# A change to a kernel

A Trainium2 kernel in Tile for eight cores. Each change is traced through the code before it is run; then its result is given, and at the end why.

## The inputs

From the reference program:

~~~python
D_MODEL = 1024
BATCH = 1
SEQ = 1024
DEPTH = 1
HEAD_DIM = 64
ATTN_HEADS = 8
ATTN_KV_HEADS = 2
ATTN_GROUP = ATTN_HEADS // ATTN_KV_HEADS
WINDOW = 128
ATTN_WIDTH = ATTN_HEADS * HEAD_DIM
ATTN_KV_WIDTH = ATTN_KV_HEADS * HEAD_DIM
RET_HEADS = 4
RET_HEAD_DIM = 128
RET_WIDTH = RET_HEADS * RET_HEAD_DIM
RET_CHUNK = 128
PEER_HEADS = 8
PEER_N_KEYS = 128
PEER_N_EXPERTS = PEER_N_KEYS * PEER_N_KEYS
PEER_QUERY_DIM = 256
PEER_HALF_DIM = PEER_QUERY_DIM // 2
PEER_TOPK = 16
PEER_BLOCK = 128
DEEPNORM_ALPHA = (2 * DEPTH) ** 0.25
DEEPNORM_BETA = (8 * DEPTH) ** -0.25
LN_EPS = 1e-5
GN_EPS = 1e-5
IN_SPLITS = (ATTN_WIDTH, ATTN_KV_WIDTH, ATTN_KV_WIDTH, RET_WIDTH, RET_WIDTH, RET_WIDTH, RET_WIDTH, D_MODEL, D_MODEL)
IN_WIDTH = sum(IN_SPLITS)
V_COLUMN_GROUPS = (2, 5)
kernel_name = "hybrid_swa_retention_peer_deepnorm"
_drawn_inputs = setup_float32
def setup_float32(seed: int = 0) -> dict:
    key = jax.random.key(0)
    ks = jax.random.split(key, 16)
    f32 = jnp.float32
    def normal(k, shape, scale):
        return jax.random.normal(k, shape, f32) * scale
    col_scale = np.concatenate([np.full((w,), DEEPNORM_BETA if i in V_COLUMN_GROUPS else 1.0, np.float32)
                                for i, w in enumerate(IN_SPLITS)])
    return {
        "x": normal(ks[0], (BATCH, SEQ, D_MODEL), 1.0),
        "w_in": normal(ks[1], (DEPTH, D_MODEL, IN_WIDTH), D_MODEL ** -0.5) * jnp.asarray(col_scale),
        "attn_sinks": normal(ks[2], (DEPTH, ATTN_HEADS), 0.5),
        "ret_gn_gain": 1.0 + normal(ks[3], (DEPTH, RET_WIDTH), 0.02),
        "w_attn_branch": normal(ks[4], (DEPTH, ATTN_WIDTH, D_MODEL), DEEPNORM_BETA * ATTN_WIDTH ** -0.5),
        "w_ret_branch": normal(ks[5], (DEPTH, RET_WIDTH, D_MODEL), DEEPNORM_BETA * RET_WIDTH ** -0.5),
        "w_out": normal(ks[6], (DEPTH, D_MODEL, D_MODEL), DEEPNORM_BETA * D_MODEL ** -0.5),
        "ln_mix_gain": 1.0 + normal(ks[7], (DEPTH, D_MODEL), 0.02),
        "ln_mix_bias": normal(ks[8], (DEPTH, D_MODEL), 0.02),
        "w_peer_query": normal(ks[9], (DEPTH, D_MODEL, PEER_HEADS * PEER_QUERY_DIM), D_MODEL ** -0.5),
        "peer_sub_keys": normal(ks[10], (DEPTH, 2, PEER_N_KEYS, PEER_HALF_DIM), PEER_HALF_DIM ** -0.5),
        "peer_down": normal(ks[11], (DEPTH, PEER_N_EXPERTS, D_MODEL), D_MODEL ** -0.5),
        "peer_up": normal(ks[12], (DEPTH, PEER_N_EXPERTS, D_MODEL), DEEPNORM_BETA),
        "ln_ffn_gain": 1.0 + normal(ks[13], (DEPTH, D_MODEL), 0.02),
        "ln_ffn_bias": normal(ks[14], (DEPTH, D_MODEL), 0.02),
    }
def setup_float32(seed=0):
    import zlib
    import numpy as np
    out = dict(_drawn_inputs(seed))
    spreads = {}
    factors = {'attn_sinks': 4.683, 'ret_gn_gain': 5.16, 'ln_ffn_gain': 2.741, 'ln_ffn_bias': 2.873}
    for name, (base, spread) in spreads.items():
        noise = np.random.default_rng([zlib.crc32(name.encode()), seed]).standard_normal(out[name].shape)
        drawn = base * np.exp(spread * noise) if base else spread * noise
        out[name] = __import__('jax').numpy.asarray(drawn.astype(out[name].dtype))
    for name, factor in factors.items():
        out[name] = (out[name] * factor).astype(out[name].dtype)
    return out
def setup_inputs():
    return {k: jnp.asarray(v).astype(jnp.bfloat16) for k, v in setup_float32(0).items()}
~~~

## The kernel

This version passes the check below. Parts that the changes do not touch are left out, as marked.

~~~python
import contextlib
import ml_dtypes
import numpy as np
import concourse.bass as bass
import concourse.tile as tile
from concourse import mybir
AF = mybir.ActivationFunctionType
ALU = mybir.AluOpType
AX = mybir.AxisListType
BF = mybir.dt.bfloat16
FH = mybir.dt.float16
F32 = mybir.dt.float32
U32 = mybir.dt.uint32
GRP = [list(range(8))]
ALPHA = 2.0 ** 0.25
EPS = 1e-5
def input_shard_spec():
    full = ("core_a", "core_b", "hbm")
    return {
        "peer_up": (None, full, None),
    }
def _tables():
# ... lines 23 to 44 left out
    sel = np.zeros((128, 24), np.float16)
# ... lines 46 to 49 left out
def kernel(tc, ins, outs):
# ... lines 51 to 62 left out
    NH = 3
    NC = 8 - NH
# ... lines 65 to 68 left out
    V, S, G, T, D = nc.vector, nc.scalar, nc.gpsimd, nc.tensor, nc.sync
    with tc.sbuf_pool(name="c", bufs=1) as gp, \
         tc.tile_pool(name="dr", bufs=1, space=bass.MemoryType.DRAM) as dp, \
# ... lines 72 to 75 left out
        def ps(dt=F32, shape=(128, 512)):
            return pq.tile(list(shape), dt, name="ps", tag="ps", bufs=8)
        ident = gp.tile([128, 128], BF, name="ident")
        S.dma_start(out=ident[:], in_=t_id[:, :])
        xall = cp.tile([128, 8, 1024], BF, name="xall", tag="w16")
        D.dma_start(out=xall[:, 0, :], in_=x_d[0, 0:128, :])
        winA = cp.tile([128, 8, 288], BF, name="winA")
# ... lines 83 to 85 left out
        xp = cp.tile([128, 1024], BF, name="xp", tag="xp")
        D.dma_start(out=xp[:], in_=x_d[0, bass.ds(prev * 128, 128), :])
        wkv = cp.tile([128, 8, 256], BF, name="wkv")
        D.dma_start(out=wkv[:], in_=win[:, :, 512:768])
        winB = cp.tile([128, 8, 320], BF, name="winB", tag="wB")
        D.dma_start(out=winB[:], in_=win[:, :, bass.ds(pid * 320 + 2304, 320)])
        identh = gp.tile([128, 128], FH, name="identh")
        D.dma_start(out=identh[:], in_=t_idh[:, :])
        tab3 = cp.tile([128, 3, 512], FH, name="tab3")
        D.dma_start(out=tab3[:], in_=t_tab[:, :, :, :].rearrange("p a h t -> p a (h t)"))
        nd = cp.tile([128, 256], BF, name="nd")
        D.dma_start(out=nd[:], in_=t_nd[bass.ds(pid, 1), :, :].rearrange("a p f -> (a p) f"))
        wts = cp.tile([128, 7, 4], FH, name="wts")
        D.dma_start(out=wts[:].rearrange("p m h -> p (m h)"), in_=t_w[bass.ds(pid, 1), :, :].rearrange("a p f -> (a p) f"))
        sink = cp.tile([128, 8], BF, name="sink")
        D.dma_start(out=sink[:], in_=ins["attn_sinks"][0:1, :].to_broadcast([128, 8]))
        gng = cp.tile([128, 512], BF, name="gng")
        D.dma_start(out=gng[:], in_=ins["ret_gn_gain"][0:1, :].to_broadcast([128, 512]))
        xc = cp.tile([128, 1024], BF, name="xc")
        D.dma_start(out=xc[:], in_=x_d[0, bass.ds(pid * 128, 128), :])
        lgr = cp.tile([16, 128], BF, name="lgr")
        D.dma_start(out=lgr[0:8, :], in_=ins["ln_mix_gain"][0].rearrange("(k p) -> k p", p=128))
        D.dma_start(out=lgr[8:16, :], in_=ins["ln_mix_bias"][0].rearrange("(k p) -> k p", p=128))
        sub = cp.tile([128, 2, 128], BF, name="sub")
        D.dma_start(out=sub[:], in_=ins["peer_sub_keys"][0].rearrange("a n d -> n a d"))
        wab = cp.tile([128, 4, 1024], BF, name="wab")
        D.dma_start(out=wab[:], in_=ins["w_attn_branch"][0].rearrange("(k p) n -> p k n", p=128))
        mhalf = gp.tile([128, 8], F32, name="mhalf")
        V.memset(mhalf[:], -0.5)
        hsA = cp.tile([128, 8, 288], FH, name="hsA")
        hsB = cp.tile([128, 8, 320], FH, name="hsB")
        hA = cp.tile([128, 8, 288], FH, name="hA")
        hB = cp.tile([128, 8, 320], FH, name="hB")
        ckv = cp.tile([128, 512], BF, name="ckv")
        ckva = cp.tile([128, 8, 512], BF, name="ckva")
        x1T = gp.tile([128, 8, 128], FH, name="x1T")
        x1A = gp.tile([128, 8, 8, 128], FH, name="x1A")
        with tc.collective(replica_groups=GRP, shared_outs=[hA[:], hB[:], ckva[:], x1A[:]], sems=4) as cc:
            xT = cp.tile([128, 8, 1024], BF, name="xT", tag="xT16")
            def tx(b):
                pt = ps(BF, (128, 8, 128))
                for k in range(8):
                    T.transpose(pt[:, k, :], xall[:, b, k * 128:(k + 1) * 128], ident[:])
                V.tensor_copy(xT[:, :, b * 128:(b + 1) * 128], pt[:])
            def mm_b(b, eng):
                p = ps()
                for k in range(8):
                    T.matmul(p[:, :320], xT[:, k, b * 128:(b + 1) * 128], winB[:, k, :], start=(k == 0), stop=(k == 7))
                eng(hsB[:, b, :], p[:, :320])
# ... lines 135 to 146 left out
            wrb = cp.tile([128, 4, 1024], BF, name="wrb")
# ... lines 148 to 151 left out
            idS = cp.tile([128, 8, 128], BF, name="idS")
            for h in range(8):
                V.tensor_scalar(idS[:, h, :], ident[:], 2.0 ** (-(h + 1)), None, op0=ALU.mult)
            nsk = cp.tile([128, 8], F32, name="nsk")
            V.tensor_scalar(nsk[:], sink[:], -1.0, None, op0=ALU.mult)
            xpT = cp.tile([128, 8, 128], BF, name="xpT")
# ... lines 158 to 162 left out
            kaT = cp.tile([128, 256], FH, name="kaT")
            vp = cp.tile([128, 128], FH, name="vp")
# ... lines 165 to 175 left out
            lgc = cp.tile([128, 16], F32, name="lgc")
            skT = gp.tile([128, 2, 128], BF, name="skT")
# ... lines 178 to 180 left out
            qv = cp.tile([128, 4, 2, 64], FH, name="qv")
            V.tensor_copy(qv[:], fa[:, 0:512].rearrange("p (g m d) -> p m g d", g=2, m=4))
            kdec = cp.tile([128, 512], FH, name="kdec")
# ... lines 184 to 189 left out
            qaT = cp.tile([128, 4, 128], FH, name="qaT")
# ... lines 191 to 198 left out
            wo = cp.tile([128, 8, 1024], BF, name="wo", tag="w16")
# ... lines 200 to 203 left out
            mx = cp.tile([128, 8], F32, name="mx")
            nmx = cp.tile([128, 8], F32, name="nmx")
            pr = cp.tile([128, 8, 256], FH, name="pr")
            sums = cp.tile([128, 8], F32, name="sums")
# ... lines 208 to 222 left out
            for hp in range(4):
# ... lines 224 to 230 left out
                if hp == 0:
                    qrT = cp.tile([128, 4, 128], FH, name="qrT")
                    V.tensor_scalar(qrT[:], pt[:, 0:4, :], 128.0 ** -0.5, None, op0=ALU.mult)
                    krT = cp.tile([128, 4, 128], FH, name="krT")
                    V.tensor_copy(krT[:], pt[:, 4:8, :])
            qrD = cp.tile([128, 4, 128], FH, name="qrD")
# ... lines 237 to 241 left out
            rP = cp.tile([128, 4, 128], FH, name="rP")
# ... lines 243 to 247 left out
            prT = cp.tile([128, 16, 128], FH, name="prT")
# ... lines 249 to 261 left out
            lng = cp.tile([128, 1024], BF, name="lng")
            D.dma_start(out=lng[:], in_=ins["ln_mix_gain"][0:1, :].to_broadcast([128, 1024]))
            lnb = cp.tile([128, 1024], BF, name="lnb")
            D.dma_start(out=lnb[:], in_=ins["ln_mix_bias"][0:1, :].to_broadcast([128, 1024]))
            wq = gp.tile([128, 8, 2048], BF, name="wq", tag="w32")
            for k in range(8):
                D.dma_start(out=wq[:, k, :], in_=ins["w_peer_query"][0, k * 128:(k + 1) * 128, :])
            for hd in range(8):
                kv = hd // 4
                for s in range(2):
                    va = vp[:, kv * 64:(kv + 1) * 64] if s == 0 else fa[:, 640 + kv * 64:640 + (kv + 1) * 64]
                    T.matmul(pav[:, hd * 64:(hd + 1) * 64], prT[:, hd * 2 + s, :], va, start=(s == 0), stop=(s == 1))
            esk = cp.tile([128, 8], F32, name="esk")
            V.tensor_tensor(esk[:], nmx[:], nsk[:], op=ALU.subtract)
            S.activation(esk[:], esk[:], AF.Exp)
            V.tensor_tensor(sums[:], sums[:], esk[:], op=ALU.add)
            rsum = cp.tile([128, 8], F32, name="rsum")
            V.reciprocal(rsum[:], sums[:])
            attn = cp.tile([128, 8, 64], FH, name="attn")
            V.tensor_tensor(attn[:], pav[:].rearrange("p (h d) -> p h d", h=8),
                            rsum[:].unsqueeze(2).to_broadcast([128, 8, 64]), op=ALU.mult)
            pro = ps()
            for h in range(4):
                hs = slice(h * 128, (h + 1) * 128)
                T.matmul(pro[:, hs], rP[:, h, :], vr[:, hs], start=True, stop=False)
                for m in range(7):
                    T.matmul(pro[:, hs], qrD[:, h, :], ckv4[:, m, :, h], start=False, stop=(m == 6))
            aT = cp.tile([128, 8, 128], FH, name="aT")
# ... lines 290 to 294 left out
            st = cp.tile([128, 4, 6], F32, name="st")
            mv = cp.tile([128, 4, 2], F32, name="mv")
# ... lines 297 to 300 left out
            rstd = cp.tile([128, 4], F32, name="rstd")
            V.tensor_scalar(rstd[:], mv[:, :, 1], EPS, None, op0=ALU.add)
            G.tensor_tensor(rstd[:], rstd[:], mhalf[:, 0:4], op=ALU.pow)
            tg = cp.tile([128, 512], FH, name="tg")
            S.activation(tg[:], fb[:, 0:512], AF.Tanh, scale=0.5)
            gsil = cp.tile([128, 512], F32, name="gsil")
            V.scalar_tensor_tensor(gsil[:], tg[:], 1.0, fb[:, 0:512], op0=ALU.add, op1=ALU.mult)
            V.scalar_tensor_tensor(gsil[:], gsil[:], 0.5, gng[:], op0=ALU.mult, op1=ALU.mult)
            tab = cp.tile([128, 2, 1024], F32, name="tab")
# ... lines 310 to 313 left out
            rn = cp.tile([128, 512], F32, name="rn")
            ret = cp.tile([128, 512], FH, name="ret")
# ... lines 316 to 329 left out
            mg = cp.tile([128, 1024], FH, name="mg")
            mgT = cp.tile([128, 8, 128], FH, name="mgT")
            for hf in range(2):
                fs = slice(hf * 512, (hf + 1) * 512)
                V.scalar_tensor_tensor(ta[:, fs], ta[:, fs], 1.0, pa[hf][:], op0=ALU.add, op1=ALU.mult)
            pb = [ps(), ps()]
            for hf in range(2):
                for c in range(4):
                    T.matmul(pb[hf][:], aT[:, 4 + c, :], wrb[:, c, hf * 512:(hf + 1) * 512], start=(c == 0), stop=(c == 3))
            for hf in range(2):
                fs = slice(hf * 512, (hf + 1) * 512)
                V.scalar_tensor_tensor(tb[:, fs], tb[:, fs], 1.0, pb[hf][:], op0=ALU.add, op1=ALU.mult)
                V.tensor_tensor(mg[:, fs], ta[:, fs], tb[:, fs], op=ALU.add)
                p = ps(FH, (128, 8, 128))
                for c in range(4):
                    T.transpose(p[:, c, :], mg[:, (hf * 4 + c) * 128:(hf * 4 + c + 1) * 128], identh[:])
                S.copy(mgT[:, hf * 4:hf * 4 + 4, :], p[:, 0:4, :])
            pz = [ps(), ps()]
            for kh in range(2):
# ... lines 349 to 351 left out
            z1 = cp.tile([128, 1024], F32, name="z1", tag="wB")
            s6 = cp.tile([128, 2, 6], F32, name="s6")
            for hf in range(2):
                fs = slice(hf * 512, (hf + 1) * 512)
                V.scalar_tensor_tensor(z1[:, fs], xc[:, fs], ALPHA, pz[hf][:], op0=ALU.mult, op1=ALU.add)
                V.bn_stats(s6[:, hf, :], z1[:, fs])
            m2 = cp.tile([128, 2], F32, name="m2")
            V.bn_aggr(m2[:], s6[:])
            r1 = cp.tile([128, 1], F32, name="r1")
            V.tensor_scalar(r1[:], m2[:, 1:2], EPS, None, op0=ALU.add)
            G.tensor_tensor(r1[:], r1[:], mhalf[:, 0:1], op=ALU.pow)
            nb = cp.tile([128, 1], F32, name="nb")
            V.scalar_tensor_tensor(nb[:], m2[:, 0:1], -1.0, r1[:], op0=ALU.mult, op1=ALU.mult)
            x1n = cp.tile([128, 1024], FH, name="x1n")
            S.activation(x1n[:, 512:1024], z1[:, 512:1024], AF.Identity, scale=r1[:], bias=nb[:])
            V.tensor_scalar(x1n[:, 0:512], z1[:, 0:512], m2[:, 0:1], r1[:], op0=ALU.subtract, op1=ALU.mult)
            for o in range(2):
# ... lines 369 to 371 left out
                for c in range(4):
                    k = o * 4 + c
                    if c < 3:
                        V.tensor_scalar(x1T[:, k, :], p[:, c, :], lgc[:, k:k + 1], lgc[:, 8 + k:9 + k], op0=ALU.mult, op1=ALU.add)
                    else:
                        S.activation(x1T[:, k, :], p[:, c, :], AF.Identity, scale=lgc[:, k:k + 1], bias=lgc[:, 8 + k:9 + k])
            cc.remote_dma_broadcast_einops(x1A[:], x1T[:], remote_sem=cc.sems[3], repeat="R p k t -> S p R k t")
            cc.wait_inc(cc.sems[3], 16, acquire=[x1A[:]])
        x1h = gp.tile([128, 1024], FH, name="x1h")
        G.tensor_tensor(x1h[:], x1n[:], lng[:], op=ALU.mult)
        G.tensor_tensor(x1h[:], x1h[:], lnb[:], op=ALU.add)
        io = gp.tile([128, 128, 16], FH, name="io")
        blk = gp.tile([128, 128], F32, name="blk")
        gb2 = gp.tile([128, 2, 128], BF, name="gb2")
        sel = gp.tile([128, 24], FH, name="sel")
        x1p = gp.tile([128, 8, 128], FH, name="x1p")
        pk3 = gp.tile([128, 3, 8, 16], FH, name="pk3")
        pT = gp.tile([128, 3, 128], FH, name="pT")
        x1d = dp.tile([128, 1024], FH, name="x1d")
        ed = dp.tile([128, 8, 16], U32, name="ed")
        gd = dp.tile([128, 8, 16], F32, name="gd")
        es1.close()
        p2 = es.enter_context(tc.sbuf_pool(name="p2", bufs=1, reuse_waits="tile"))
        pp = es.enter_context(tc.psum_pool(name="pp", bufs=1))
        def ps1(dt=F32, shape=(128, 512)):
            return pp.tile(list(shape), dt, name="ps1", tag="ps1", bufs=4)
        def ps2(dt=F32, shape=(128, 1024)):
            return pp.tile(list(shape), dt, name="ps2", tag="ps2", bufs=2)
        act = p2.tile([128, 16, NC, 128], FH, name="act")
        uw = p2.tile([128, 16, 1024], BF, name="uw")
        grv = [p2.tile([128, 8, 256], FH, name="grv%d" % c) for c in range(8)]
        yrv = [p2.tile([128, 8, 128], BF, name="yrv%d" % c, tag="yrv", bufs=8) for c in range(8)]
        orv = [t[:, :, 0:128].bitcast(BF) for t in grv]
        es3 = contextlib.ExitStack()
        p3 = es3.enter_context(tc.sbuf_pool(name="p3", bufs=1, reuse_waits="tile"))
        dsrc = ins["peer_down"][0].rearrange("(i j) d -> j i d", j=128)
        dst = []
        def load_down(q):
            t = p3.tile([128, 2, 1024], BF, name="dst%d" % q, tag="dst", bufs=4)
            D.dma_start(out=t[:], in_=dsrc[:, bass.ds(pid * 16 + q * 2, 2), :])
            dst.append(t)
        gate0 = p3.tile([128, 2, 1024], BF, name="gate0", tag="dst", bufs=4)
        V.tensor_copy(gate0[0:1, 0, 0:1], x1T[0:1, 7, 0:1])
        D.dma_start(out=gate0[:], in_=dsrc[:, bass.ds(pid * 16, 2), :])
        dst.append(gate0)
        for q in range(1, 4):
            load_down(q)
        qT = p3.tile([128, 16, 128], FH, name="qT")
        hs_ = p3.tile([128, 16, 128], F32, name="hs_", tag="hs")
        def query(g):
            p = ps1()
            for j in range(4):
                for k in range(8):
                    T.matmul(p[:, j * 128:(j + 1) * 128], wq[:, k, (g * 4 + j) * 128:(g * 4 + j + 1) * 128], x1T[:, k, :],
                             start=(k == 0), stop=(k == 7))
            S.copy(qT[:, g * 4:g * 4 + 4, :], p[:].rearrange("p (a t) -> p a t", a=4))
        def score(g):
            p = ps1()
            for j in range(4):
                T.matmul(p[:, j * 128:(j + 1) * 128], qT[:, g * 4 + j, :], skT[:, j % 2, :], start=True, stop=True)
            S.copy(hs_[:, g * 4:g * 4 + 4, :], p[:].rearrange("p (a t) -> p a t", a=4))
        query(0)
        query(1)
        score(0)
        query(2)
        score(1)
        query(3)
        score(2)
        score(3)
        dwT = gp.tile([128, 16, 8, 128], BF, name="dwT", tag="w32")
        def trans(i):
            p = ps1(BF, (128, 8, 128))
            for k in range(8):
                T.transpose(p[:, k, :], dst[i // 2][:, i % 2, k * 128:(k + 1) * 128], ident[:])
            S.copy(dwT[:, i, :, :], p[:])
            if i % 2 and i // 2 + 4 < 8:
                load_down(i // 2 + 4)
        def down(i):
            p = ps2()
            for hf in range(2):
                for k in range(8):
                    T.matmul(p[:, hf * 512:hf * 512 + 64 * NC], dwT[:, i, k, :], x1A[:, hf * 4:(hf + 1) * 4, k, 0:16 * NC],
                             start=(k == 0), stop=(k == 7))
            for hf in range(2):
                S.activation(act[:, i].rearrange("p c (r t) -> p r c t", r=8)[:, hf * 4:hf * 4 + 4],
                             p[:, hf * 512:hf * 512 + 64 * NC].rearrange("p (r c t) -> p r c t", r=4, c=NC), AF.Gelu)
        hv = p3.tile([128, 16, 16], F32, name="hv")
        hi = p3.tile([128, 16, 16], U32, name="hi")
        for sg in range(16):
            row = hs_[:, sg, :]
            V.max(hv[:, sg, 0:8], row)
            V.max_index(hi[:, sg, 0:8], hv[:, sg, 0:8], row)
            V.match_replace(row, hv[:, sg, 0:8], row, -3e38)
            V.max(hv[:, sg, 8:16], row)
            V.max_index(hi[:, sg, 8:16], hv[:, sg, 8:16], row)
        cand = p3.tile([128, 8, 112], F32, name="cand")
        hv4 = hv[:].rearrange("p (h a) s -> p h a s", a=2)
        V.tensor_tensor(cand[:, :, 0:64].rearrange("p h (a b) -> p h a b", a=4),
                        hv4[:, :, 0, 0:4].unsqueeze(3).to_broadcast([128, 8, 4, 16]),
                        hv4[:, :, 1, :].unsqueeze(2).to_broadcast([128, 8, 4, 16]), op=ALU.add)
        V.tensor_tensor(cand[:, :, 64:112].rearrange("p h (a b) -> p h a b", a=12),
                        hv4[:, :, 0, 4:16].unsqueeze(3).to_broadcast([128, 8, 12, 4]),
                        hv4[:, :, 1, 0:4].unsqueeze(2).to_broadcast([128, 8, 12, 4]), op=ALU.add)
        for i in range(8):
            trans(i)
        D.dma_start(out=x1d[:], in_=x1h[:])
        D.dma_start(out=x1p[:], in_=x1d[:].flatten().rearrange("(c p f) -> p c f", c=8, p=128))
        D.dma_start(out=io[:].rearrange("p a b -> p (a b)"), in_=t_io[0:1, :].to_broadcast([128, 2048]))
        D.dma_start(out=sel[:], in_=t_sel[:, :])
        D.dma_start(out=blk[:], in_=t_blk[:, :])
        for a, nm in ((0, "ln_ffn_gain"), (1, "ln_ffn_bias")):
            D.dma_start(out=gb2[:, a, :], in_=ins[nm][0].rearrange("(q f) -> q f", q=8).unsqueeze(0).to_broadcast([16, 8, 128]))
        usrc = ins["peer_up"][0].rearrange("(i j) d -> j i d", j=128)
        for b4 in range(4):
            D.dma_start(out=uw[:, b4 * 4:(b4 + 1) * 4, :], in_=usrc[:, b4 * 4:(b4 + 1) * 4, :])
        for i in range(6):
            down(i)
            trans(8 + i)
        tv = p3.tile([128, 8, 16], F32, name="tv")
        ti = p3.tile([128, 8, 16], U32, name="ti")
        for h in range(8):
            row = cand[:, h, :]
            V.max(tv[:, h, 0:8], row)
            V.max_index(ti[:, h, 0:8], tv[:, h, 0:8], row)
            V.match_replace(row, tv[:, h, 0:8], row, -3e38)
            V.max(tv[:, h, 8:16], row)
            V.max_index(ti[:, h, 8:16], tv[:, h, 8:16], row)
        gt = p3.tile([128, 8, 16], F32, name="gt")
        V.tensor_tensor(gt[:], tv[:], tv[:, :, 0:1].to_broadcast([128, 8, 16]), op=ALU.subtract)
        S.activation(gt[:], gt[:], AF.Exp)
        hie = p3.tile([128, 16, 16, 16], FH, name="hie", tag="hs")
        S.copy(hie[:].rearrange("p x s k -> p (x s) k"),
               hi[:].rearrange("p x s -> p (x s)").unsqueeze(2).to_broadcast([128, 256, 16]))
        ab = p3.tile([128, 4, 128], U32, name="ab")
        tif = ti[:].rearrange("p h k -> p (h k)")
        V.tensor_scalar(ab[:, 0, :], tif, 4, None, op0=ALU.logical_shift_right)
        V.tensor_scalar(ab[:, 1, :], tif, 15, None, op0=ALU.bitwise_and)
        V.tensor_scalar(ab[:, 2, :], tif, 2, None, op0=ALU.logical_shift_right)
        V.tensor_scalar(ab[:, 3, :], tif, 3, None, op0=ALU.bitwise_and)
        abf = p3.tile([128, 4, 128], F32, name="abf")
        V.tensor_copy(abf[:], ab[:])
        lo = p3.tile([128, 128], F32, name="lo")
        V.tensor_scalar(lo[:], abf[:, 0, :], 3.5, None, op0=ALU.is_gt)
        V.scalar_tensor_tensor(abf[:, 2, :], abf[:, 2, :], -12.0, abf[:, 0, :], op0=ALU.add, op1=ALU.subtract)
        V.tensor_tensor(abf[:, 3, :], abf[:, 3, :], abf[:, 1, :], op=ALU.subtract)
        V.tensor_tensor(abf[:, 2:4, :], abf[:, 2:4, :], lo[:].unsqueeze(1).to_broadcast([128, 2, 128]), op=ALU.mult)
        abh = p3.tile([128, 2, 8, 16], FH, name="abh")
        V.tensor_tensor(abh[:].rearrange("p a h k -> p a (h k)"), abf[:, 0:2, :], abf[:, 2:4, :], op=ALU.add)
        hie4 = hie[:].rearrange("p (h a) s k -> p a h s k", a=2)
        oh = p3.tile([128, 8, 16, 16], FH, name="oh")
        for a in range(2):
            V.tensor_tensor(oh[:], abh[:, a].unsqueeze(2).to_broadcast([128, 8, 16, 16]),
                            io[:, 0:16, :].unsqueeze(1).to_broadcast([128, 8, 16, 16]), op=ALU.is_equal)
            V.tensor_tensor(oh[:], oh[:], hie4[:, a], op=ALU.mult)
            for w in (8, 4, 2):
                V.tensor_tensor(oh[:, :, 0:w, :], oh[:, :, 0:w, :], oh[:, :, w:2 * w, :], op=ALU.add)
            V.tensor_tensor(pk3[:, a], oh[:, :, 0, :], oh[:, :, 1, :], op=ALU.add)
        ef = p3.tile([128, 8, 16], F32, name="ef")
        V.scalar_tensor_tensor(ef[:], pk3[:, 0], 128.0, pk3[:, 1], op0=ALU.mult, op1=ALU.add)
        eu = p3.tile([128, 8, 16], U32, name="eu")
        V.tensor_copy(eu[:], ef[:])
        D.dma_start(out=ed[:], in_=eu[:])
        gs = p3.tile([128, 8], F32, name="gs")
        V.tensor_reduce(gs[:], gt[:], axis=AX.X, op=ALU.add)
        V.reciprocal(gs[:], gs[:])
        V.tensor_tensor(gt[:], gt[:], gs[:].unsqueeze(2).to_broadcast([128, 8, 16]), op=ALU.mult)
        D.dma_start(out=gd[:], in_=gt[:])
        V.tensor_copy(pk3[:, 2], gt[:])
        for i in (6, 7):
            down(i)
            trans(8 + i)
        pt = ps1(FH, (128, 8, 128))
        for a in range(3):
            T.transpose(pt[:, a, :], pk3[:, a].rearrange("p h k -> p (h k)"), identh[:])
        V.tensor_copy(pT[:], pt[:, 0:3, :])
        es3.close()
        p4 = es.enter_context(tc.sbuf_pool(name="p4", bufs=1, reuse_waits="tile"))
        down(8)
        with tc.collective(replica_groups=GRP, shared_outs=[t[:] for t in grv + yrv], sems=24) as cc:
            xr, ei, gc, acc = {}, {}, {}, {}
            for c in range(NC, 8):
                cs = slice(c * 16, (c + 1) * 16)
                ei[c] = p4.tile([128, 16], U32, name="ei%d" % c)
                D.dma_start(out=ei[c][:], in_=ed[cs].rearrange("t h k -> h t k"))
                gc[c] = p4.tile([128, 16], F32, name="gc%d" % c)
                D.dma_start(out=gc[c][:], in_=gd[cs].rearrange("t h k -> h t k"))
                xr[c] = p4.tile([128, 1024], FH, name="xr%d" % c, tag="xr", bufs=2)
                D.dma_start(out=xr[c][:], in_=x1d[cs, :].unsqueeze(0).to_broadcast([8, 16, 1024]))
                acc[c] = p4.tile([128, 16], F32, name="acc%d" % c)
                V.memset(acc[c][:], 0.0)
            gbuf = {}
            def gather(c, k):
                t = p4.tile([128, 1024], BF, name="gb", tag="gb", bufs=5)
                G.indirect_dma_start(out=t[:], out_offset=None, in_=ins["peer_down"][0],
                                     in_offset=bass.IndirectOffsetOnAxis(ap=ei[c][:, k:k + 1], axis=0))
                gbuf[c, k] = t
            def dot(c, k):
                t = gbuf.pop((c, k))
                pd = p4.tile([128, 1024], FH, name="pd", tag="pd", bufs=2)
                V.tensor_tensor(pd[:], t[:], xr[c][:], op=ALU.mult)
                S.activation(pd[:], pd[:], AF.Copy, accum_out=acc[c][:, k:k + 1])
            def weigh(c):
                gl = p4.tile([128, 16], F32, name="gl", tag="gl", bufs=2)
                S.activation(gl[:], acc[c][:], AF.Gelu)
                V.tensor_tensor(gl[:], gl[:], gc[c][:], op=ALU.mult)
                L = p4.tile([128, 8, 16], FH, name="L", tag="L", bufs=2)
                V.tensor_tensor(L[:], gl[:].unsqueeze(1).to_broadcast([128, 8, 16]),
                                sel[:, 0:8].unsqueeze(2).to_broadcast([128, 8, 16]), op=ALU.mult)
                p = ps1()
                T.matmul(p[:, 0:16], L[:].rearrange("p h k -> p (h k)"), sel[:, 8:24], start=True, stop=True)
                V.tensor_copy(pT[:, 2, c * 16:(c + 1) * 16], p[:, 0:16])
            AB = {}
            def onehot(c):
                A = p4.tile([128, 128, 16], FH, name="A", tag="A", bufs=2)
                B = p4.tile([128, 128, 16], FH, name="B", tag="B", bufs=1)
                ts_ = slice(c * 16, (c + 1) * 16)
                bc = lambda a: pT[:, a, ts_].unsqueeze(1).to_broadcast([128, 128, 16])
                V.tensor_tensor(A[:], io[:], bc(0), op=ALU.is_equal)
                V.tensor_tensor(A[:], A[:], bc(2), op=ALU.mult)
                V.tensor_tensor(B[:], io[:], bc(1), op=ALU.is_equal)
                AB[c] = (A, B)
            def gates(c):
                A, B = AB.pop(c)
                gs_ = p4.tile([128, 8, 16, 16], FH, name="gs_", tag="gs_", bufs=2)
                gv = gs_[:].rearrange("p r i t -> p (r i) t")
                for t4 in range(4):
                    p = ps1()
                    for j in range(4):
                        t = t4 * 4 + j
                        T.matmul(p[:, j * 128:(j + 1) * 128], B[:, :, t], A[:, :, t], start=True, stop=True)
                    S.copy(gv[:, :, t4 * 4:(t4 + 1) * 4], p[:].rearrange("p (t i) -> p i t", t=4))
                cc.remote_dma_broadcast_einops(grv[c][:], gs_[:].rearrange("p r i t -> p r (i t)"),
                                               remote_sem=cc.sems[c], rearrange="R p S x -> S p R x")
                cc.wait_inc(cc.sems[c], 16, acquire=[grv[c][:]])
            def mult(c):
                a = act[:, :, c % NC, :].rearrange("p i (r t) -> p i r t", r=8)
                g = grv[c][:].rearrange("p r (i t) -> p i r t", i=16)
                if c < NC:
                    V.tensor_tensor(a, a, g, op=ALU.mult)
                else:
                    V.tensor_copy(a, g)
            ups = {}
            def up(c, dh):
                if dh == 0:
                    ups[c] = (ps2(), p4.tile([128, 1024], BF, name="part", tag="part", bufs=2))
                p, part = ups[c]
                ds_ = slice(dh * 512, (dh + 1) * 512)
                for i in range(16):
                    T.matmul(p[:, ds_], act[:, i, c % NC, :], uw[:, i, ds_], start=(i == 0), stop=(i == 15))
                (S.copy if dh == 0 else V.tensor_copy)(part[:, ds_], p[:, ds_])
                if dh:
                    cc.remote_dma_broadcast_einops(yrv[c][:], part[:], remote_sem=cc.sems[8 + c],
                                                   rearrange="R (S t) (c f) -> S (t c) R f", sizes=dict(c=8))
                    cc.wait_inc(cc.sems[8 + c], 16, acquire=[yrv[c][:]])
            fin = {}
            def finish_a(c):
                p = ps1()
                for r in range(8):
                    T.matmul(p[:, 0:128], ident[:], yrv[c][:, r, :], start=(r == 0), stop=(r == 7))
                z = p4.tile([128, 128], F32, name="z", tag="z", bufs=2)
                sq = p4.tile([128, 128], F32, name="sq", tag="sq", bufs=1)
                ss = p4.tile([128, 2], F32, name="ss", tag="ss", bufs=2)
                V.scalar_tensor_tensor(z[:], x1p[:, c, :], ALPHA, p[:, 0:128], op0=ALU.mult, op1=ALU.add, accum_out=ss[:, 0:1])
                S.activation(sq[:], z[:], AF.Square, accum_out=ss[:, 1:2])
                fin[c] = (z, ss)
            def finish_b(c):
                z, ss = fin.pop(c)
                pm = ps1()
                T.matmul(pm[:, 0:2], blk[:], ss[:], start=True, stop=True)
                mm = p4.tile([128, 2], F32, name="mm", tag="mm", bufs=2)
                V.tensor_copy(mm[:], pm[:, 0:2])
                vr_ = p4.tile([128, 1], F32, name="vr_", tag="vr_", bufs=2)
                V.scalar_tensor_tensor(vr_[:], mm[:, 0:1], mm[:, 0:1], mm[:, 1:2], op0=ALU.mult, op1=ALU.subtract)
                V.tensor_scalar(vr_[:], vr_[:], -1.0, EPS, op0=ALU.mult, op1=ALU.add)
                G.tensor_tensor(vr_[:], vr_[:], mhalf[:, 0:1], op=ALU.pow)
                V.tensor_scalar(z[:], z[:], mm[:, 0:1], vr_[:], op0=ALU.subtract, op1=ALU.mult)
                V.tensor_tensor(z[:], z[:], gb2[:, 0, :], op=ALU.mult)
                ob = p4.tile([128, 128], BF, name="ob", tag="ob", bufs=2)
                V.tensor_tensor(ob[:], z[:], gb2[:, 1, :], op=ALU.add)
                cc.remote_dma_broadcast_einops(orv[c], ob[:], remote_sem=cc.sems[16 + c], repeat="R p f -> S p R f")
                cc.wait_inc(cc.sems[16 + c], 16, acquire=[orv[c]])
                D.dma_start(out=out[0].flatten().rearrange("(r c p f) -> c p r f", r=8, c=8, p=128)[c], in_=orv[c])
            jobs = []
            for c in range(NC, 8):
                jobs += [("dot", c, k) for k in range(16)] + [("fin", c)]
            gq = [(c, k) for c in range(NC, 8) for k in range(16)]
            def feed(n):
                for _ in range(n):
                    if gq:
                        gather(*gq.pop(0))
            def work(n):
                for _ in range(n):
                    if not jobs:
                        return
                    j = jobs.pop(0)
                    if j[0] == "dot":
                        dot(j[1], j[2])
                        feed(1)
                    else:
                        weigh(j[1])
                        onehot(j[1])
                        return
            feed(5)
            onehot(0)
            down(9)
            down(10)
            gates(0)
            onehot(1)
            down(11)
            gates(1)
            onehot(2)
            work(3)
            down(12)
            gates(2)
            onehot(3)
            work(3)
            down(13)
            gates(3)
            onehot(4)
            down(14)
            work(3)
            gates(4)
            down(15)
            mult(0)
            ready = NC
            for c in range(8):
                up(c, 0)
                if c:
                    finish_a(c - 1)
                if c + 1 < 8:
                    mult(c + 1)
                work(5)
                up(c, 1)
                if c:
                    finish_b(c - 1)
                work(5)
                while ready in AB:
                    gates(ready)
                    ready += 1
            finish_a(7)
            finish_b(7)
~~~

## The check

Each version is built for the chip and then run in the instruction-level simulator with its race detector on. The run must end, and the outputs must be finite and agree with the reference within bounds. A version can fail by a data race, a semaphore race, a deadlock, NaN or inf, wrong values, a read of memory that it has not written, or a refusal by the build. The simulator fills memory that was never written with NaN and refuses most reads of bytes that still belong to an earlier tile. Tile gives a tile its slot at its first write; tiles of one tag take their slots in the order in which the code first writes them, while other ready work may be reordered; a deadlock over slots is found when the kernel is built.

## Change 1, to the kernel above

~~~diff
--- before.py
+++ after.py
@@ -407,45 +407,42 @@
         dsrc = ins["peer_down"][0].rearrange("(i j) d -> j i d", j=128)
         dst = []
         def load_down(q):
-            t = p3.tile([128, 2, 1024], BF, name="dst%d" % q, tag="dst", bufs=4)
+            t = p3.tile([128, 2, 1024], BF, name="dst%d" % q, tag="dst", bufs=3)
             D.dma_start(out=t[:], in_=dsrc[:, bass.ds(pid * 16 + q * 2, 2), :])
             dst.append(t)
-        gate0 = p3.tile([128, 2, 1024], BF, name="gate0", tag="dst", bufs=4)
+        gate0 = p3.tile([128, 2, 1024], BF, name="gate0", tag="dst", bufs=3)
         V.tensor_copy(gate0[0:1, 0, 0:1], x1T[0:1, 7, 0:1])
         D.dma_start(out=gate0[:], in_=dsrc[:, bass.ds(pid * 16, 2), :])
         dst.append(gate0)
-        for q in range(1, 4):
+        for q in range(1, 3):
             load_down(q)
         qT = p3.tile([128, 16, 128], FH, name="qT")
         hs_ = p3.tile([128, 16, 128], F32, name="hs_", tag="hs")
-        def query(g):
+        def query(h):
             p = ps1()
-            for j in range(4):
+            for j in range(2):
                 for k in range(8):
-                    T.matmul(p[:, j * 128:(j + 1) * 128], wq[:, k, (g * 4 + j) * 128:(g * 4 + j + 1) * 128], x1T[:, k, :],
+                    T.matmul(p[:, j * 128:(j + 1) * 128], wq[:, k, (h * 2 + j) * 128:(h * 2 + j + 1) * 128], x1T[:, k, :],
                              start=(k == 0), stop=(k == 7))
-            S.copy(qT[:, g * 4:g * 4 + 4, :], p[:].rearrange("p (a t) -> p a t", a=4))
-        def score(g):
+            S.copy(qT[:, h * 2:h * 2 + 2, :], p[:, 0:256].rearrange("p (a t) -> p a t", a=2))
+        def score(h):
             p = ps1()
-            for j in range(4):
-                T.matmul(p[:, j * 128:(j + 1) * 128], qT[:, g * 4 + j, :], skT[:, j % 2, :], start=True, stop=True)
-            S.copy(hs_[:, g * 4:g * 4 + 4, :], p[:].rearrange("p (a t) -> p a t", a=4))
+            for j in range(2):
+                T.matmul(p[:, j * 128:(j + 1) * 128], qT[:, h * 2 + j, :], skT[:, j, :], start=True, stop=True)
+            S.copy(hs_[:, h * 2:h * 2 + 2, :], p[:, 0:256].rearrange("p (a t) -> p a t", a=2))
         query(0)
-        query(1)
-        score(0)
-        query(2)
-        score(1)
-        query(3)
-        score(2)
-        score(3)
+        for h in range(1, 8):
+            query(h)
+            score(h - 1)
+        score(7)
         dwT = gp.tile([128, 16, 8, 128], BF, name="dwT", tag="w32")
         def trans(i):
             p = ps1(BF, (128, 8, 128))
             for k in range(8):
                 T.transpose(p[:, k, :], dst[i // 2][:, i % 2, k * 128:(k + 1) * 128], ident[:])
             S.copy(dwT[:, i, :, :], p[:])
-            if i % 2 and i // 2 + 4 < 8:
-                load_down(i // 2 + 4)
+            if i % 2 and i // 2 + 3 < 8:
+                load_down(i // 2 + 3)
         def down(i):
             p = ps2()
             for hf in range(2):
@@ -457,13 +454,19 @@
                              p[:, hf * 512:hf * 512 + 64 * NC].rearrange("p (r c t) -> p r c t", r=4, c=NC), AF.Gelu)
         hv = p3.tile([128, 16, 16], F32, name="hv")
         hi = p3.tile([128, 16, 16], U32, name="hi")
-        for sg in range(16):
-            row = hs_[:, sg, :]
-            V.max(hv[:, sg, 0:8], row)
-            V.max_index(hi[:, sg, 0:8], hv[:, sg, 0:8], row)
-            V.match_replace(row, hv[:, sg, 0:8], row, -3e38)
-            V.max(hv[:, sg, 8:16], row)
-            V.max_index(hi[:, sg, 8:16], hv[:, sg, 8:16], row)
+        def top16(rows, vals, idxs):
+            for r, v in zip(rows, vals):
+                V.max(v[:, 0:8], r)
+            for r, v, x in zip(rows, vals, idxs):
+                V.max_index(x[:, 0:8], v[:, 0:8], r)
+            for r, v in zip(rows, vals):
+                V.match_replace(r, v[:, 0:8], r, -3e38)
+            for r, v in zip(rows, vals):
+                V.max(v[:, 8:16], r)
+            for r, v, x in zip(rows, vals, idxs):
+                V.max_index(x[:, 8:16], v[:, 8:16], r)
+        for sg in range(0, 16, 2):
+            top16([hs_[:, sg + u, :] for u in range(2)], [hv[:, sg + u, :] for u in range(2)], [hi[:, sg + u, :] for u in range(2)])
         cand = p3.tile([128, 8, 112], F32, name="cand")
         hv4 = hv[:].rearrange("p (h a) s -> p h a s", a=2)
         V.tensor_tensor(cand[:, :, 0:64].rearrange("p h (a b) -> p h a b", a=4),
@@ -484,24 +487,20 @@
         usrc = ins["peer_up"][0].rearrange("(i j) d -> j i d", j=128)
         for b4 in range(4):
             D.dma_start(out=uw[:, b4 * 4:(b4 + 1) * 4, :], in_=usrc[:, b4 * 4:(b4 + 1) * 4, :])
-        for i in range(6):
+        for i in range(8):
             down(i)
             trans(8 + i)
+        down(8)
         tv = p3.tile([128, 8, 16], F32, name="tv")
         ti = p3.tile([128, 8, 16], U32, name="ti")
-        for h in range(8):
-            row = cand[:, h, :]
-            V.max(tv[:, h, 0:8], row)
-            V.max_index(ti[:, h, 0:8], tv[:, h, 0:8], row)
-            V.match_replace(row, tv[:, h, 0:8], row, -3e38)
-            V.max(tv[:, h, 8:16], row)
-            V.max_index(ti[:, h, 8:16], tv[:, h, 8:16], row)
+        for h in range(0, 8, 2):
+            top16([cand[:, h + u, :] for u in range(2)], [tv[:, h + u, :] for u in range(2)], [ti[:, h + u, :] for u in range(2)])
         gt = p3.tile([128, 8, 16], F32, name="gt")
         V.tensor_tensor(gt[:], tv[:], tv[:, :, 0:1].to_broadcast([128, 8, 16]), op=ALU.subtract)
         S.activation(gt[:], gt[:], AF.Exp)
         hie = p3.tile([128, 16, 16, 16], FH, name="hie", tag="hs")
-        S.copy(hie[:].rearrange("p x s k -> p (x s) k"),
-               hi[:].rearrange("p x s -> p (x s)").unsqueeze(2).to_broadcast([128, 256, 16]))
+        for a in range(2):
+            S.copy(hie[:, a * 8:a * 8 + 8], hi[:].rearrange("p (h a) s -> p a h s", a=2)[:, a].unsqueeze(3).to_broadcast([128, 8, 16, 16]))
         ab = p3.tile([128, 4, 128], U32, name="ab")
         tif = ti[:].rearrange("p h k -> p (h k)")
         V.tensor_scalar(ab[:, 0, :], tif, 4, None, op0=ALU.logical_shift_right)
@@ -517,15 +516,13 @@
         V.tensor_tensor(abf[:, 2:4, :], abf[:, 2:4, :], lo[:].unsqueeze(1).to_broadcast([128, 2, 128]), op=ALU.mult)
         abh = p3.tile([128, 2, 8, 16], FH, name="abh")
         V.tensor_tensor(abh[:].rearrange("p a h k -> p a (h k)"), abf[:, 0:2, :], abf[:, 2:4, :], op=ALU.add)
-        hie4 = hie[:].rearrange("p (h a) s k -> p a h s k", a=2)
-        oh = p3.tile([128, 8, 16, 16], FH, name="oh")
-        for a in range(2):
-            V.tensor_tensor(oh[:], abh[:, a].unsqueeze(2).to_broadcast([128, 8, 16, 16]),
-                            io[:, 0:16, :].unsqueeze(1).to_broadcast([128, 8, 16, 16]), op=ALU.is_equal)
-            V.tensor_tensor(oh[:], oh[:], hie4[:, a], op=ALU.mult)
-            for w in (8, 4, 2):
-                V.tensor_tensor(oh[:, :, 0:w, :], oh[:, :, 0:w, :], oh[:, :, w:2 * w, :], op=ALU.add)
-            V.tensor_tensor(pk3[:, a], oh[:, :, 0, :], oh[:, :, 1, :], op=ALU.add)
+        oh = p3.tile([128, 16, 16, 16], FH, name="oh")
+        V.tensor_tensor(oh[:], abh[:].rearrange("p a h k -> p (a h) k").unsqueeze(2).to_broadcast([128, 16, 16, 16]),
+                        io[:, 0:16, :].unsqueeze(1).to_broadcast([128, 16, 16, 16]), op=ALU.is_equal)
+        V.tensor_tensor(oh[:], oh[:], hie[:], op=ALU.mult)
+        for w in (8, 4, 2):
+            V.tensor_tensor(oh[:, :, 0:w, :], oh[:, :, 0:w, :], oh[:, :, w:2 * w, :], op=ALU.add)
+        V.tensor_tensor(pk3[:, 0:2].rearrange("p a h k -> p (a h) k"), oh[:, :, 0, :], oh[:, :, 1, :], op=ALU.add)
         ef = p3.tile([128, 8, 16], F32, name="ef")
         V.scalar_tensor_tensor(ef[:], pk3[:, 0], 128.0, pk3[:, 1], op0=ALU.mult, op1=ALU.add)
         eu = p3.tile([128, 8, 16], U32, name="eu")
@@ -537,16 +534,14 @@
         V.tensor_tensor(gt[:], gt[:], gs[:].unsqueeze(2).to_broadcast([128, 8, 16]), op=ALU.mult)
         D.dma_start(out=gd[:], in_=gt[:])
         V.tensor_copy(pk3[:, 2], gt[:])
-        for i in (6, 7):
-            down(i)
-            trans(8 + i)
+        down(9)
+        down(10)
         pt = ps1(FH, (128, 8, 128))
         for a in range(3):
             T.transpose(pt[:, a, :], pk3[:, a].rearrange("p h k -> p (h k)"), identh[:])
         V.tensor_copy(pT[:], pt[:, 0:3, :])
         es3.close()
         p4 = es.enter_context(tc.sbuf_pool(name="p4", bufs=1, reuse_waits="tile"))
-        down(8)
         with tc.collective(replica_groups=GRP, shared_outs=[t[:] for t in grv + yrv], sems=24) as cc:
             xr, ei, gc, acc = {}, {}, {}, {}
             for c in range(NC, 8):
@@ -568,17 +563,23 @@
             def dot(c, k):
                 t = gbuf.pop((c, k))
                 pd = p4.tile([128, 1024], FH, name="pd", tag="pd", bufs=2)
-                V.tensor_tensor(pd[:], t[:], xr[c][:], op=ALU.mult)
-                S.activation(pd[:], pd[:], AF.Copy, accum_out=acc[c][:, k:k + 1])
-            def weigh(c):
+                if k % 4 == 3:
+                    V.scalar_tensor_tensor(pd[:], t[:], 1.0, xr[c][:], op0=ALU.mult, op1=ALU.mult, accum_out=acc[c][:, k:k + 1])
+                else:
+                    V.tensor_tensor(pd[:], t[:], xr[c][:], op=ALU.mult)
+                    S.activation(pd[:], pd[:], AF.Copy, accum_out=acc[c][:, k:k + 1])
+            Ls = {}
+            def weigh_a(c):
                 gl = p4.tile([128, 16], F32, name="gl", tag="gl", bufs=2)
                 S.activation(gl[:], acc[c][:], AF.Gelu)
                 V.tensor_tensor(gl[:], gl[:], gc[c][:], op=ALU.mult)
                 L = p4.tile([128, 8, 16], FH, name="L", tag="L", bufs=2)
                 V.tensor_tensor(L[:], gl[:].unsqueeze(1).to_broadcast([128, 8, 16]),
                                 sel[:, 0:8].unsqueeze(2).to_broadcast([128, 8, 16]), op=ALU.mult)
+                Ls[c] = L
+            def weigh_b(c):
                 p = ps1()
-                T.matmul(p[:, 0:16], L[:].rearrange("p h k -> p (h k)"), sel[:, 8:24], start=True, stop=True)
+                T.matmul(p[:, 0:16], Ls.pop(c)[:].rearrange("p h k -> p (h k)"), sel[:, 8:24], start=True, stop=True)
                 V.tensor_copy(pT[:, 2, c * 16:(c + 1) * 16], p[:, 0:16])
             AB = {}
             def onehot(c):
@@ -651,62 +652,71 @@
                 cc.remote_dma_broadcast_einops(orv[c], ob[:], remote_sem=cc.sems[16 + c], repeat="R p f -> S p R f")
                 cc.wait_inc(cc.sems[16 + c], 16, acquire=[orv[c]])
                 D.dma_start(out=out[0].flatten().rearrange("(r c p f) -> c p r f", r=8, c=8, p=128)[c], in_=orv[c])
-            jobs = []
-            for c in range(NC, 8):
-                jobs += [("dot", c, k) for k in range(16)] + [("fin", c)]
-            gq = [(c, k) for c in range(NC, 8) for k in range(16)]
+            todo = [(c, k) for c in range(NC, 8) for k in range(16)]
+            gq = list(todo)
+            stage = {}
             def feed(n):
                 for _ in range(n):
                     if gq:
                         gather(*gq.pop(0))
-            def work(n):
+            def dots(n):
                 for _ in range(n):
-                    if not jobs:
-                        return
-                    j = jobs.pop(0)
-                    if j[0] == "dot":
-                        dot(j[1], j[2])
+                    if todo:
+                        c, k = todo.pop(0)
+                        dot(c, k)
                         feed(1)
-                    else:
-                        weigh(j[1])
-                        onehot(j[1])
-                        return
+                        if k == 15:
+                            stage[c] = 0
+            def advance_pe():
+                for c in list(stage):
+                    if stage[c] == 1:
+                        weigh_b(c)
+                        onehot(c)
+                        stage[c] = 2
+                    elif stage[c] == 2:
+                        gates(c)
+                        del stage[c]
+            def advance_dve():
+                for c in list(stage):
+                    if stage[c] == 0:
+                        weigh_a(c)
+                        stage[c] = 1
             feed(5)
             onehot(0)
-            down(9)
-            down(10)
+            down(11)
             gates(0)
             onehot(1)
-            down(11)
+            down(12)
             gates(1)
             onehot(2)
-            work(3)
-            down(12)
+            dots(3)
+            down(13)
             gates(2)
             onehot(3)
-            work(3)
-            down(13)
+            dots(3)
+            down(14)
             gates(3)
             onehot(4)
-            down(14)
-            work(3)
+            dots(3)
+            down(15)
             gates(4)
-            down(15)
             mult(0)
-            ready = NC
             for c in range(8):
+                advance_pe()
                 up(c, 0)
                 if c:
                     finish_a(c - 1)
-                if c + 1 < 8:
+                if c + 1 < NC:
                     mult(c + 1)
-                work(5)
+                advance_dve()
+                dots(5)
+                advance_pe()
                 up(c, 1)
                 if c:
                     finish_b(c - 1)
-                work(5)
-                while ready in AB:
-                    gates(ready)
-                    ready += 1
+                if NC <= c + 1 < 8:
+                    mult(c + 1)
+                advance_dve()
+                dots(5)
             finish_a(7)
             finish_b(7)
~~~

### Trace

1. Hunks in order.
 - `dst` tag: `bufs=4` becomes 3, with prefetch of q 1..2 instead of 1..3.
 - `query`/`score`: eight passes over two groups replace four passes over four. They touch PSUM tag `ps1`, `qT` and `hs_`.
 - `trans`: reloads `i // 2 + 3`.
 - `top16`: runs two rows stage by stage over `hs_`/`hv`/`hi`, and later over `cand`/`tv`/`ti`.
 - The loop of `down`/`trans(8 + i)` grows from 6 to 8 trips, and `down(8)` moves ahead of the second top-k.
 - `hie` becomes a-major, and `oh` grows to [128,16,16,16] with one pass.
 - `down(9)`, `down(10)` replace `down(6)`, `down(7)` before `pT`.
 - `dot`: every fourth k uses one vector instruction with `accum_out`.
 - `weigh` splits into `weigh_a` and `weigh_b` with `Ls`.
 - The job list becomes `todo`, `stage`, `advance_pe`, `advance_dve`, and `mult` calls move.

2. `dst` with three slots: is any index read before its load?
 - The list starts with q=0,1,2. `trans(1)` appends 3, `trans(3)` 4, `trans(5)` 5, `trans(7)` 6 and `trans(9)` 7; `trans(11)` would need 5+3=8 and stops.
 - `trans(6)` reads `dst[3]`, `trans(8)` reads `dst[4]` and `trans(14)` reads `dst[7]`, all appended earlier.
 - Slot reuse: q=3 takes the slot of q=0, whose last readers are `trans(0)` and `trans(1)`, written before that load. q=7 takes q=4's slot after `trans(9)`.
 - On the sync queue, load 3 waits for transposes of tile 0, which need no later load. No cycle forms.

3. Space in p3.
 - `dst` loses one slot of 2×1024×2 = 4096 bytes. `oh` grows from 8×256×2 = 4096 to 8192.
 - The net change is zero, and p4 has no new tile.

4. `query(h)`: trip 0 writes columns 0:256 of a `ps1` tile from `wq` columns 0..255; trip 7 uses 1792..2047.
 - The copy reads exactly `p[:, 0:256]` with a=2, so the unwritten half is never read.
 - Each j finishes its k group before the next `start`. By the Trainium skill's PSUM page a first matmul clears the bits of the bank and not its data, so j=1 leaves j=0's finished sums intact.
 - `score(h)` uses `skT[:, j, :]`. The old `j % 2` on index g*4+j gave the same key half for index 2h+j.
 - Calls: query 0..7 and score 0..7, each score after its query.
 - `dwT` shares `w32` with `wq`. Its first write, in `trans(0)`, comes after `query(7)`.

5. `top16`: does batching mix rows?
 - For sg=0 the calls are max 0, max 1, index 0, index 1, replace 0, replace 1, max 0, max 1, index 0, index 1. The first index reads the row before its replacement, the second after; that is the per-row order of the old code.
 - Last trip sg=14 covers 14 and 15. For `cand`, h=6 covers 6 and 7.
 - Each call names its own `v` and `r`, so Tile sees the dependencies. The Trainium skill does not say how a value load and its find are kept adjacent; each pair comes from a single `max_index` call.

6. `hie`: `hi` viewed as (h a) gives, for each a, [128,8,16], broadcast to 16 in k.
 - It is written at `a * 8 : a * 8 + 8`, so row a*8+h holds half a of head h.
 - `abh` flattened as (a h) has the same index, and `pk3[:, 0:2]` flattened as (a h) takes the result.
 - Both halves are written before `hie[:]` is read. The slot shared with `hs_` has 8192 bytes in both uses, and the last `hs_` read is the sixteenth row's second index.
 - The reduction 16→8→4→2→1 over s is kept.

7. `down` coverage: 0..7 in the loop, 8 after it, 9 and 10 before `pt`, then 11, 12, 13, 14, 15. All sixteen run once.
 - `trans(8..15)` all precede `down(8)`, so `dwT` is written for each.
 - `act[:, i]` is complete in the code before `mult(0)`.

8. The new instruction `V.scalar_tensor_tensor(pd[:], t[:], 1.0, xr[c][:], op0=ALU.mult, op1=ALU.mult, accum_out=acc[c][:, k:k + 1])`: is it legal, and does it sum?
 - All operands are SBUF tiles of 128 partitions; `acc` is F32.
 - `finish_a` uses the same form with `accum_out=ss[:, 0:1]` on a tile without a memset. There op1 is add, here mult. Were the reduction to follow op1, values would be wrong; the Trainium skill describes a running accumulator for fused reduction without naming the operator for this instruction.
 - Overwrite and add-to-zero agree, because `acc` is memset to 0. This remains a residual doubt, not a finding.

9. The stage machine by hand, with NC=5. Three `dots(3)` calls give 9.
 - c=0: 14, then 19; the sixteenth sets `stage[5]=0` in the second batch.
 - c=1: `advance_dve` runs `weigh_a(5)`; dots 24; `advance_pe` runs `weigh_b(5)` and `onehot(5)`; dots 29.
 - c=2: `gates(5)`; dots 34 sets `stage[6]=0`; the second `advance_dve` runs `weigh_a(6)`; dots 39.
 - c=3: `weigh_b(6)`, `onehot(6)`; dots 44; `gates(6)`; dots 48 sets `stage[7]=0`.
 - c=4: `weigh_a(7)`, then `weigh_b(7)`, `onehot(7)`.
 - c=5: `gates(7)`.
 Every `Ls.pop` follows its store.

10. `mult`: 0 before the loop, 1..4 at c=0..3, then 5 at the end of c=4, 6 at c=5 and 7 at c=6.
 - `gates(5)` came at c=2, `gates(6)` at c=3 and `gates(7)` at the start of c=5. Each precedes its `mult`.
 - `act` columns 0, 1, 2 are reused after `up(0)`, `up(1)`, `up(2)`.

11. Slots in p4. `B` has one slot; the sequence is onehot(n), gates(n), onehot(n+1) throughout, including 5, 6, 7 in step 9. `A` therefore fits as well.
 - `gb` has five slots; `feed(5)` then one gather per dot keeps gather n+5 after dot n.
 - `xr[7]` waits for xr[5]'s dots, ending at the sixteenth; no DMA those dots need stands behind it on that queue.
 - `ps2` holds two tiles, and at most one up pair is open at a time while `weigh_b` and `gates` use `ps1`.

12. Remote traffic: does an early reply land on a `grv[c]` still being read?
 - `orv[c]` aliases `grv[c]`. A peer runs `finish_b(c)` after reading `yrv[c]`, which holds this core's `part`, sent after `up(c, 1)` and so after `mult(c)`. `cc.wait_inc(cc.sems[8 + c], 16, acquire=[yrv[c][:]])` closes that.
 - Semaphores c, 8+c and 16+c are each used once. All cores run the same order, and each `cc.wait_inc` is written after this core's own send on that semaphore, so no wait precedes the send of its own round that its peers depend on.

13. No fault follows from the printed lines. `_tables` is partly left out, but the new code uses `io` as before. The riskiest new access is the `act` column rewrite by the late `mult(5)`, closed by `if NC <= c + 1 < 8:` after `gates(5)` and `up(0, 1)`. The open doubt is the accumulation operator of step 8. The forecast is a pass.

Verdict before the run: it passes the check (chance of passing: 83 in 100).

### Result

The version passed the check.

## Why change 1 passed

A near version read memory that it had not written, or went out of bounds:

~~~text
concourse.bass_interp.WorkerFailure: Worker process crashed during simulation: 1 (exit code 1), 2 (exit code 1), 3 (exit code 1), 4 (exit code 1), 5 (exit code 1), 6 (exit code 1), 7 (exit code 1), 8 (exit code 1)
Worker 1 raised RuntimeError: Attempt to read data for sbuf tensor grv7_813 (id: 93) accessed memory that's potentially conflicting with
- xT_162 (line 124, id: 31)
(The other workers' errors are in this exception's `raised`, and on stderr.)
~~~

From that version to this one:

~~~diff
--- before.py
+++ after.py
@@ -690,13 +690,13 @@
             gates(1)
             onehot(2)
-            dots(2)
+            dots(3)
             down(13)
             gates(2)
             onehot(3)
-            dots(2)
+            dots(3)
             down(14)
             gates(3)
             onehot(4)
-            dots(2)
+            dots(3)
             down(15)
             gates(4)
@@ -707,14 +707,16 @@
                 if c:
                     finish_a(c - 1)
-                if c + 1 < 8:
+                if c + 1 < NC:
                     mult(c + 1)
                 advance_dve()
-                dots(4)
+                dots(5)
                 advance_pe()
                 up(c, 1)
                 if c:
                     finish_b(c - 1)
+                if NC <= c + 1 < 8:
+                    mult(c + 1)
                 advance_dve()
-                dots(4)
+                dots(5)
             finish_a(7)
             finish_b(7)
~~~

The place most likely to break is `mult(7)`, whose `V.tensor_copy(a, g)` reads `grv[7]`. The cores' broadcasts in `gates(7)` fill that buffer, and this core announces their arrival only in its own `gates(7)`, by `cc.wait_inc(cc.sems[c], 16, acquire=[grv[c][:]])`. That line executes nothing: it makes this core's later reads and writes of `grv[c]` wait for the count. A read written before it waits for nothing. This rule is a settled fact of the tools.

In the near version three `dots(2)` and two `dots(4)` per trip reach 46 of 48 by the end of c=4. The last dot falls in c=5's first batch, `weigh_a(7)` late in c=5, `weigh_b(7)` and `onehot(7)` at the start of c=6. `mult(7)` then stands in c=6's first half, and `gates(7)` only in the `advance_pe()` after it. The message agrees: the read of `grv7_813` met bytes that still belonged to `xT_162`.

Here `dots(3)` and `dots(5)` finish at c=3, so `gates(7)` comes at the start of c=5. `if NC <= c + 1 < 8:` also puts `mult(7)` after c=6's second `advance_pe()`. By the count either edit alone restores the order; neither was run alone. In the kernel before the change, `while ready in AB:` reached `gates(7)` at the end of c=4.

On a chip. No chip run of this version is shown, and a pass in the simulator leaves that open.

The trace in hindsight. The forecast was right. Steps 9 and 10 decided it: the count 9, 14, 19, 24, 29, 34, 39, 44, 48 is right, and `gates(5)`, `gates(6)`, `gates(7)` do come at c=2, c=3 and the start of c=5, before their `mult` calls at c=4, 5 and 6. Step 13 called `mult(5)` the riskiest access, while the near version broke at `mult(7)`, which step 10 had covered. Step 8 left the operator of the accumulated `scalar_tensor_tensor` open, and step 5 the pairing of value load and find; the pass settles both for the simulator only.

To carry over. When work is spread over loop trips by a staged queue, count the trip in which the last item's receive is announced and compare it with the trip that first reads the buffer, and within one trip compare their order; `cc.wait_inc` protects this core's reads and writes of the buffer only if they are written after it.
